# A change to a kernel

A Trainium2 kernel in Tile. Each change is traced through the code before it is run; then its result is given, and at the end why.

## The inputs

From the reference program:

~~~python
D_MODEL = 1024
BATCH = 1
SEQ = 256
DEPTH = 1
HEAD_DIM = 64
GRID_W = 64
NA_HEADS = 8
NA_WIN_ROWS = 8
NA_WIN_COLS = 16
NA_QCOL_BLOCK = 16
NA_KCOL_BLOCK = NA_QCOL_BLOCK + NA_WIN_COLS
DIL_CONFIGS = ((128, 1), (512, 4), (2048, 16))
DIL_HEADS_PER_GROUP = 4
DIL_N_GROUPS = len(DIL_CONFIGS)
DIL_QBLOCK = 64
ROT_DIM = HEAD_DIM // 4
ROPE_THETA = 500000.0
NA_WIDTH = NA_HEADS * HEAD_DIM
DIL_WIDTH = DIL_N_GROUPS * DIL_HEADS_PER_GROUP * HEAD_DIM
DIL_OUT_WIDTH = DIL_HEADS_PER_GROUP * HEAD_DIM
IN_WIDTH = 3 * NA_WIDTH + 3 * DIL_WIDTH + 2 * D_MODEL
PEER_HEADS = 8
PEER_NKEYS = 128
PEER_NEXPERTS = PEER_NKEYS * PEER_NKEYS
PEER_QDIM = 256
PEER_TOPK = 16
PEER_CHUNK = 256
PLE_DIM = 256
RMS_EPS = 1e-6
CHUNK = 64
Q_BLOCK = 128
MIX_WIDTH = D_MODEL
POOL_WIDTH = MIX_WIDTH // 2
POOL_WINDOWS = (2, 4, 8, 16)
POOL_GROUPS = len(POOL_WINDOWS)
POOL_GROUP_DIM = POOL_WIDTH // POOL_GROUPS
ATTN_WIDTH = MIX_WIDTH - POOL_WIDTH
DIFF_HEAD_DIM = 64
D_FF = 2816
EPS = 1e-6
def setup_inputs(seed=0):
    out = dict(first_inputs(seed))
    for name, value in second_inputs(seed + 1).items():
        if name != "x":
            out[name + "_2"] = value
    return out
def setup_inputs(seed=0):
    import zlib
    import numpy as np
    out = dict(_drawn_inputs(seed))
    spreads = {}
    factors = {'qk_norm_na': 3.072,
     'qk_norm_dil': 3.832,
     'norm_ple': 5.058,
     'lambda_q1_2': 2.919,
     'conv_b_2': 5.147,
     'pool_scale_2': 2.752,
     'attn_norm_g_2': 3.005,
     'norm_ffn_g_2': 3.534}
    for name, (base, spread) in spreads.items():
        noise = np.random.default_rng([zlib.crc32(name.encode()), seed]).standard_normal(out[name].shape)
        drawn = base * np.exp(spread * noise) if base else spread * noise
        out[name] = jnp.asarray(drawn.astype(out[name].dtype))
    for name, factor in factors.items():
        out[name] = (out[name] * factor).astype(out[name].dtype)
    return out
~~~

## The kernel

This version passes the check below. Parts that the changes do not touch are left out, as marked.

~~~python
from contextlib import ExitStack, contextmanager
import numpy as np
import concourse.bass as bass
import concourse.tile as tile
from concourse import mybir
from concourse._compat import with_exitstack
F32 = mybir.dt.float32
F32R = mybir.dt.float32r
F16 = mybir.dt.float16
BF = mybir.dt.bfloat16
I32 = mybir.dt.int32
U32 = mybir.dt.uint32
AF = mybir.ActivationFunctionType
OP = mybir.AluOpType
AX = mybir.AxisListType
PSUM = bass.MemoryType.PSUM
P = 128
S = 256
D = 1024
KD = D // P
# ... lines 21 to 23 left out
TOPK = 16
NROUTE = 48
NFIRST = 112
# ... lines 27 to 29 left out
TMIX = 3
# ... lines 31 to 34 left out
PD = 1
PE_ = 2
PF = 1
D0 = 1
D1 = 2
D2 = 2
D3 = 2
DP = 1
ROWAT = 1
# ... lines 44 to 59 stand in the diff
C_ID, C_BONE, C_INVF = 0, 128, 256
N_CONST = 257
ROW = [TOPK // (r + 1) for r in range(TOPK)]
OFF = [sum(ROW[:r]) for r in range(TOPK)]
NCAND = sum(ROW)
class HL:
    def __init__(self, hi, lo):
        self.hi, self.lo = hi, lo
    def __getitem__(self, i):
        return HL(self.hi[i], self.lo[i])
class Stream:
    def __init__(self, ctx, tc, nc, units, raw_bufs=4, part_bufs=3):
        self.tc, self.nc, self.units = tc, nc, units
        self.raw_bufs, self.ahead = raw_bufs, part_bufs - 1
        self.raw_pool = ctx.enter_context(tc.tile_pool(name="wraw", bufs=raw_bufs))
        self.part_pools = [ctx.enter_context(tc.tile_pool(name="wpart", bufs=part_bufs))]
        self.raw, self.part = {}, {}
        self.product = None
        self.loaded = self.split_to = self.used = 0
    def extend(self, ctx, bufs):
        self.part_pools.append(ctx.enter_context(self.tc.tile_pool(name="wpart2", bufs=bufs)))
        self.ahead += bufs
    def pieces(self, i, w):
        return [slice(0, w)] if i else [slice(0, w // 2), slice(w // 2, w)]
    def load(self, n):
        while self.loaded < min(n, len(self.units)):
            src = self.units[self.loaded]
            w = src.shape[1]
            r = self.raw_pool.tile([P, 1024], F32, name="wr", tag="wr")
            for c in self.pieces(self.loaded, w):
                self.nc.sync.dma_start(r[:, c], src[:, c])
            self.raw[self.loaded] = (r, w)
            self.loaded += 1
    def split(self, n):
        while self.split_to < min(n, len(self.units)):
            i = self.split_to
            self.load(i + 1)
            r, w = self.raw.pop(i)
            pool = self.part_pools[i % len(self.part_pools)]
            hi = pool.tile([P, 1024], F32R, name="wh", tag="wh")
            lo = pool.tile([P, 1024], F32R, name="wl", tag="wl")
            for c in self.pieces(i, w):
                self.last = [self.nc.scalar.activation(hi[:, c], r[:, c], AF.Copy).ins,
                             self.nc.vector.tensor_tensor(lo[:, c], r[:, c], hi[:, c].bitcast(F32), op=OP.subtract).ins]
            self.part[i] = HL(hi, lo)
            self.split_to += 1
            self.load(self.split_to + self.raw_bufs)
# ... lines 107 to 112 left out
    def get(self, ahead=None):
        i = self.used
        self.split(i + 1 + (self.ahead if ahead is None else ahead))
        self.used += 1
        return self.part.pop(i)
class Background:
    def __init__(self, stream):
        self.stream = stream
        self.jobs = []
        self.width = 1
    def add(self, gen):
        self.jobs.append(gen)
    def step(self, n=1):
        for _ in range(n):
            done = []
            for job in self.jobs[:self.width]:
                try:
                    with self.stream.first():
                        next(job)
                except StopIteration:
                    done.append(job)
            self.jobs = [j for j in self.jobs if j not in done]
    def drain(self):
        while self.jobs:
            self.step()
class Order:
# ... lines 139 to 143 left out
    def edge(self, after, before):
        info = mybir.DependencyInfo(mybir.DependencyClass.NoSync, mybir.DependencyReason.DATA)
        self.tc.add_manual_dep(after, before.name, info, reason="order")
# ... lines 147 to 168 left out
def pause(n):
    for _ in range(n):
        yield
def run(gen):
    for _ in gen:
        pass
@with_exitstack
def block_kernel(ctx, tc, nc, a, out, dbg=None):
    TT, TS, STT, ACT = nc.vector.tensor_tensor, nc.vector.tensor_scalar, nc.vector.scalar_tensor_tensor, nc.scalar.activation
    MM = nc.tensor.matmul
    def debug(name, ap):
        if dbg is not None and name in dbg:
            nc.sync.dma_start(dbg[name], ap)
    cst = ctx.enter_context(tc.tile_pool(name="cst", bufs=1))
    keep = ctx.enter_context(tc.tile_pool(name="keep", bufs=1))
    pmm = ctx.enter_context(tc.tile_pool(name="pmm", bufs=2, space=PSUM))
    ptr = ctx.enter_context(tc.tile_pool(name="ptr", bufs=2, space=PSUM))
    def even(pool, shape, name, dtype=F32, bufs=None):
        t = pool.tile([P, 512 // (4 if dtype in (F32, U32) else 2)], dtype, name=name, **({} if bufs is None else {"bufs": bufs}))
        n = int(np.prod(shape))
        v = t[:, :n]
        if len(shape) > 1:
            v = v.rearrange("p (a b) -> p a b", a=shape[0])
        return v
# ... lines 193 to 197 left out
    ident = cst.tile([P, P], F32, name="ident")
    nc.scalar.dma_start(ident, a["con"][:, :P])
    load_x(0)
    small = cst.tile([P, N_SMALL], F32, name="small")
# ... lines 202 to 215 left out
    cst.tile([P, 32], F32, name="room")
# ... lines 217 to 239 left out
    st = Stream(ctx, tc, nc, units, raw_bufs=4, part_bufs=3)
# ... lines 241 to 243 left out
    bg = Background(st)
    order = Order(tc, nc)
    hT = HL(keep.tile([P, KD, S], F32R, name="h_hi"), keep.tile([P, KD, S], F32R, name="h_lo"))
    def mm3(o, l, r, start, stop):
        MM(o, lhsT=l.hi, rhs=r.hi, start=start, stop=False)
        MM(o, lhsT=l.hi, rhs=r.lo, start=False, stop=False)
        st.product = MM(o, lhsT=l.lo, rhs=r.hi, start=False, stop=stop).ins
    def split(dst, src):
        ins = ACT(dst.hi, src, AF.Copy)
        TT(dst.lo, src, dst.hi.bitcast(F32), op=OP.subtract)
        return ins
    def even_odd(ap):
        return ap.rearrange("p (t n) -> p n t", t=2)
    def in_order(ap):
        return ap.rearrange("p (n t) -> p n t", t=2)
    def rms_rstd(pool, small_pool=None):
        if small_pool is not None or isinstance(pool, type):
            own = small_pool or pool
            ss, rstd = own.tile([P, 2, 2], F32, name="ss"), own.tile([P, 2], F32, name="rstd")
        else:
            ss, rstd = even(pool, (2, 2), "ss"), even(pool, (2,), "rstd")
# ... lines 265 to 276 left out
    class Norm:
# ... lines 278 to 298 left out
        def rest(self):
            self.transposes(1, 1)
            self.evacuate(1)
    def token_row(pool, rstd, ordered=False):
        dg = pool.tile([P, 2, P], F32, name="dg", bufs=1)
        for t in range(2):
            TS(dg[:, t, :], ident, rstd[:, t:t + 1], None, op0=OP.mult)
        p = ptr.tile([P, S], F32, name="row", tag="mm")
        MM(p, lhsT=ones, rhs=dg, start=True, stop=True)
        row = pool.tile([P, S], F32, name="row", bufs=1)
        if ordered:
            ACT(in_order(row), even_odd(p), AF.Copy)
        else:
            ACT(row, p, AF.Copy)
        return row
    def rescale(pool, row, dst, bufs=2):
        for k in range(0, KD, 2):
            r = pool.tile([P, 2, S], F32, name="rsc", bufs=bufs)
            TT(r, hT.hi[:, k:k + 2, :].bitcast(F32), hT.lo[:, k:k + 2, :].bitcast(F32), op=OP.add)
            TT(r, r, row[:, None, :].to_broadcast([P, 2, S]), op=OP.mult)
            split(dst[:, k:k + 2, :], r)
            yield
    def feature_unit(o, w, rhs, half=None):
        for i, k in enumerate(KORDER):
            if i == HOOK and half is not None:
                half()
            mm3(o, w[:, k * P:(k + 1) * P], rhs[:, k, :], i == 0, i == KD - 1)
    def new_acc():
        return [pacc.tile([P, 512], F32, name=f"acc{i}") for i in range(4)]
    def token_unit(acc, w, lhs, k, first, last):
        for t in range(2):
            for n in range(2):
                mm3(acc[2 * t + n], lhs[:, k, t * P:(t + 1) * P], w[:, n * 512:(n + 1) * 512], first, last)
    def finish(acc, lhs_k, add, norm=None, tokens_first=False):
        if norm is not None:
            order.begin()
        ws = [st.get(len(lhs_k) - 1 - i) for i in range(len(lhs_k))]
        quarters = [(t, n) for t in range(2) for n in range(2)] if tokens_first else [(t, n) for n in range(2) for t in range(2)]
        for b, (t, n) in enumerate(quarters):
            for i, w in enumerate(ws):
                l, k = lhs_k[i]
                mm3(acc[2 * t + n], l[:, k, t * P:(t + 1) * P], w[:, n * 512:(n + 1) * 512], False, i == len(ws) - 1)
            add(t, n)
            if len(st.part_pools) > 1:
                st.split(st.used + max(1, b))
            elif b in (1, 3):
                st.split(st.used + b // 2 + 1)
            if norm is not None and b:
                if b == 3:
                    norm.evacuate(0, slice(EARLY, 4))
# ... lines 349 to 360 stand in the diff
            c = slice(n * 512, (n + 1) * 512)
            TT(x[:, t, c], x[:, t, c], acc[2 * t + n], op=OP.add)
        return add
    with ExitStack() as ph:
        big = ph.enter_context(tc.tile_pool(name="b1", bufs=1))
        norm = Norm(G_MIX, second=ptr)
        for n in range(2):
            for t in range(2):
                if (t, n) != (1, 1):
                    norm.transposes(t, n)
            if n == 0:
                norm.evacuate(0)
# ... lines 373 to 375 left out
        mask = big.tile([P, 2, 512], BF, name="mask")
        with tc.tile_pool(name="mraw", bufs=1) as nr:
# ... lines 378 to 380 left out
            raw = nr.tile([P, P], F32, name="bones_raw")
            nc.sync.dma_start(raw, a["con"][:, C_BONE:C_BONE + P])
            ACT(bones, raw, AF.Copy)
        tiny = ph.enter_context(tc.tile_pool(name="t1", bufs=2))
        tiny.tile([P, 24], F32, name="room")
        wk = ph.enter_context(tc.tile_pool(name="w1", bufs=2))
# ... lines 387 to 393 left out
        psc = banks.enter_context(tc.tile_pool(name="psc", bufs=2, space=PSUM))
        def head_norm(raw, sq, dst, g0, rope):
            ss = ptr.tile([P, 2, S], F32, name="tr", tag="mm")
            MM(ss, lhsT=bones, rhs=sq.hi, start=True, stop=False)
            MM(ss, lhsT=bones, rhs=sq.lo, start=False, stop=True)
            yield
            rs = wk.tile([P, 2, S], F32, name="rs")
            ACT(rs, ss, AF.Ln, scale=1.0 / 64, bias=eps)
# ... lines 402 to 412 left out
        def scores():
            return psc.tile([P, 1024], F32, name="sc")
        def dilated(cj):
            yield from pause(PA)
            both = [scores() for _ in range(2)]
            ins = []
# ... lines 419 to 421 left out
            for qt in range(2):
                q = slice(qt * P, (qt + 1) * P)
                for g in range(3):
                    for h, sc in enumerate(both):
                        row = slice(64 * h, 64 * h + 64)
# ... lines 427 to 431 left out
            rest = [dilated_rest(2 * cj + h, sc) for h, sc in enumerate(both)]
# ... lines 433 to 435 left out
        def dilated_rest(j, sc):
            po, cj = 64 * (j % 2), j // 2
            row = slice(po, po + 64)
            mx = tiny.tile([P, 8], F32, name="mx")
            nc.vector.tensor_reduce(mx[:, 0:2], sc.rearrange("p (a b) -> p a b", a=2), axis=AX.X, op=OP.max)
            TS(mx[:, 2:4], mx[:, 0:2], -0.125, None, op0=OP.mult)
            pr = wk.tile([P, 2, 512], F32, name="pr", tag="pr")
# ... lines 443 to 466 left out
        def neighbourhood(hp):
            bias = wk.tile([P, 4, S], F32, name="pr", tag="pr")
# ... lines 469 to 471 left out
            sc = scores()
            ins = []
# ... lines 474 to 480 left out
            pr = bias.rearrange("p a b -> p (a b)")
            STT(pr, sc, 0.125, pr, op0=OP.mult, op1=OP.add)
            mx = tiny.tile([P, 12], F32, name="mxn")
# ... lines 484 to 508 left out
        for i, (c, n) in enumerate(((512, 512), (1024, 256), (0, 512))):
            ps = scores()
            per = 1024 // n
            for kk in range(KD // per):
# ... lines 513 to 519 left out
                if i == 0 and kk == 1:
                    rstd = rms_rstd(wk, tiny)
# ... lines 522 to 529 left out
        bg.width = WIDTH[0]
        late = ()
        for i in range(10):
            ps = pmm.tile([P, 2, S], F32, name="mm", tag="mm")
# ... lines 534 to 538 left out
            raw = wk.tile([P, 2, S], F32, name="raw", bufs=3)
# ... lines 540 to 543 left out
            split(sq, sf)
            if i < 6:
                cj, g = divmod(i, 3)
                jobs = [dilated(cj)] if g == 2 else []
                late = heads(raw, sq, qkd[:, :, 2 * g + cj, :], QK_DIL, True, jobs)
            else:
                late = heads(raw, sq, qka[:, :, i - 6, :], QK_NA, False, [neighbourhood(i - 6)])
        for i in range(8):
            ps = pmm.tile([P, 2, S], F32, name="mm", tag="mm")
            for j in range(2):
                feature_unit(ps[:, j, :], st.get(), hP)
                if i == 0 and j == LJ:
                    run(late)
                bg.step(STEPS[1])
            ACT(gates[:, 2 * i:2 * i + 2, :], ps, AF.Copy)
        bg.drain()
        banks.close()
        banks = ExitStack()
        pacc = banks.enter_context(tc.tile_pool(name="pacc", bufs=1, space=PSUM))
        with tc.issue_after(neighbourhood.last.ins):
            for i in range(4):
                ACT(gates[:, i::4, :], gates[:, i::4, :], AF.Sigmoid)
        def branch(c):
            w = st.get()
            ps = pmm.tile([P, 2, S], F32, name="mm", tag="mm")
            for k in range(4):
                mm3(ps[:, 0, :], w[:, k * P:(k + 1) * P], o_na[:, k, :], k == 0, k == 3)
            for k in range(2):
                mm3(ps[:, 1, :], w[:, (4 + k) * P:(5 + k) * P], o_dil[:, k, :], k == 0, k == 1)
            m = wk.tile([P, 2, S], F32, name="mg")
            TT(m, ps, gates[:, c::8, :], op=OP.mult)
            ms = wk.tile([P, S], F32, name="ms")
            TT(ms, m[:, 0, :], m[:, 1, :], op=OP.add)
            split(mT[:, c, :], ms)
        acc = new_acc()
        for k in range(TAIL):
            branch(k)
        for k in range(KD - TAIL):
            branch(k + TAIL)
            token_unit(acc, st.get(), mT, k, k == 0, False)
# ... lines 584 to 589 stand in the diff
        G = big.tile([P, NFIRST, S], F32, name="G")
        sel = big.tile([P, S // 4, 4, 4], F16, name="sel")
        iota2 = big.tile([P, NKEY, 2], F16, name="iota2")
        nc.gpsimd.iota(iota2, pattern=[[1, NKEY], [0, 2]], base=0, channel_multiplier=0, allow_small_or_imprecise_dtypes=True)
        work = G[:, 40:, :].rearrange("p a b -> p (a b)")
        used = [0]
        def scratch(n, shape=None, dtype=F32):
            v = work[:, used[0]:used[0] + n]
            used[0] += n
            if dtype != F32:
                v = v.bitcast(dtype)
            if shape is not None:
# ... lines 602 to 604 left out
        class Scratch:
            @staticmethod
            def tile(shape, dtype, name, bufs=1):
                return scratch(int(np.prod(shape[1:])) // (2 if dtype == BF else 1), tuple(shape[1:]) if len(shape) > 2 else None, dtype)
        qT = scratch(16 * S, (16, S))
        sS = [scratch(16 * NKEY, (16, NKEY)) for _ in range(2)]
# ... lines 611 to 613 left out
        vs = [scratch(256, (8, 2, TOPK)) for _ in range(2)]
        ixs = [scratch(256, (8, 2, TOPK), U32) for _ in range(2)]
        cand = scratch(8 * NCAND, (8, NCAND))
        fx = scratch(128, (2, TOPK, 8), F16)
        sc = scratch(128, (8, TOPK))
# ... lines 619 to 628 left out
        assert used[0] <= 72 * S
# ... lines 630 to 651 left out
        bg.width = 1
        for i in range(8):
            ps = pmm.tile([P, 2, S], F32, name="mm", tag="mm")
            for j in range(2):
# ... lines 656 to 658 left out
                else:
                    feature_unit(ps[:, j, :], st.get(0), hT, norm.rest)
                    rstd = rms_rstd(Scratch)
# ... lines 662 to 729 left out
        def gate_group(g, n):
# ... lines 731 to 742 left out
            for part, lo, hi in ((G, 0, NFIRST), (G2, NFIRST, NKEY)):
                m = min(max(n, lo), hi)
                if m > lo:
                    STT(part[:, :m - lo, sl], gates[:, lo:m], 1.0 / GSCALE, part[:, :m - lo, sl], op0=OP.mult, op1=OP.mult)
                if m < hi:
                    ACT(part[:, m - lo:, sl], gates[:, m:hi], AF.Copy, scale=1.0 / GSCALE)
        def slot(i):
            return G[:, i, :] if i < NFIRST else G2[:, i - NFIRST, :]
        done = 0
        for i in range(NKEY):
            ps = pacc.tile([P, 512], F32, name=f"acc{i % 6 - 2}") if i % 6 > 1 else pmm.tile([P, 512], F32, name="mm", tag="mm")
            ps = ps[:, :S]
            feature_unit(ps, st.get(), hP if i < 8 else hT)
            if i == 0:
                scores(7)
                for t in range(2):
                    bg.add(routing(t))
            if i == 2:
                for d, r in ((hT.hi, hP.hi), (hT.lo, hP.lo)):
                    ACT(d, r.bitcast(F32), AF.Copy)
            if i == 7:
                normed.close()
                G2 = ph.enter_context(tc.tile_pool(name="G2", bufs=1)).tile([P, NKEY - NFIRST, S], F32, name="G2")
            n = 4 * done
            if n:
                ge = wk.tile([P, S], F32, name="ge")
                ACT(ge[:, :n], ps[:, :n], AF.Gelu)
                TT(slot(i)[:, :n], slot(i)[:, :n], ge[:, :n], op=OP.mult)
            if n < S:
                ACT(slot(i)[:, n:], ps[:, n:], AF.Gelu)
            if i < NROUTE:
                bg.step(USTEP)
            else:
                bg.drain()
                goal = min(S // 4, (i + 1 - NROUTE) * (S // 4) // (NKEY - 3 - NROUTE))
                while done < goal:
                    gate_group(done, i + 1)
                    done += 1
        acc = new_acc()
        held = []
        for i in range(NKEY):
            if i % 2 == 0:
                av = wk.tile([P, 2, 2, S], F32R, name="av", tag="act")
                av = HL(av[:, 0], av[:, 1])
# ... lines 787 to 792 stand in the diff
        finish(acc, held, add_to_x(acc), norm)
        debug("x2", x)
# ... lines 795 to 847 stand in the diff
        pp = big.tile([P, 4, 512], F32, name="pp")
        def embed():
            praw = big.tile([P, 2, S], F32, name="praw")
            nc.sync.dma_start(praw, a["p"])
            pT = HL(big.tile([P, 2, S], F32R, name="p_h"), big.tile([P, 2, S], F32R, name="p_l"))
            split(pT, praw)
            wp = [st.get(1), st.get(1)]
            for i in range(4):
                t, n = divmod(i, 2)
                ps = pmm.tile([P, 512], F32, name="pp", tag="mm")
                for k in range(2):
                    mm3(ps, pT[:, k, t * P:(t + 1) * P], wp[k][:, n * 512:(n + 1) * 512], k == 0, k == 1)
                ACT(pp[:, i, :], ps, AF.Copy)
        acc = new_acc()
        sg = big.tile([P, 4, 512], F32, name="sg")
        rstd = None
        def begin():
            nonlocal rstd
# ... lines 866 to 872 stand in the diff
            TT(sg[:, i, :], sg[:, i, :], pp[:, i, :], op=OP.mult)
            TT(x[:, t, c], x[:, t, c], sg[:, i, :], op=OP.add)
        norm2 = Norm(G_MIX2, ordered=True)
        token_stage(acc, hT, range(KD), add, norm2, {0: begin, 3: embed}, TPLE)
        debug("x3", x)
    with ExitStack() as ph:
        big = ph.enter_context(tc.tile_pool(name="b4", bufs=1))
        wk = ph.enter_context(tc.tile_pool(name="w4", bufs=2))
        qk = big.tile([P, 2, 4, S], F32, name="qk")
        vp = big.tile([P, 2, 2, 512], F32, name="vp")
        mix = HL(big.tile([P, KD, S], F32R, name="mx_h"), big.tile([P, KD, S], F32R, name="mx_l"))
        def rope(raw, dst):
            r2 = wk.tile([P, 2, S], F32, name="r2")
            nc.vector.stream_shuffle(r2, raw, [i ^ 16 for i in range(32)])
            r1 = wk.tile([P, 2, S], F32, name="r1")
            TT(r1, raw, trig[:, 0:1, :].to_broadcast([P, 2, S]), op=OP.mult)
            TT(r2, r2, trig[:, 1:2, :].to_broadcast([P, 2, S]), op=OP.mult)
            TT(dst, r1, r2, op=OP.add)
        def differential(h):
            yield from pause(D0)
            base = psc.tile([P, 2, 512], F32, name="sc")
            ins = []
            for qt in range(2):
                e = P * (qt + 1)
                sc = base[:, :, qt * P:qt * P + e]
                for n in range(2):
                    po = 64 * n
                    ins.append(MM(sc[:, n, :], lhsT=qk[po:po + 64, 0, h, qt * P:(qt + 1) * P], rhs=qk[po:po + 64, 1, h, :e], start=qt == 0, stop=False))
            for qt in range(2):
                for n in range(2):
# ... lines 903 to 923 stand in the diff
            for kt in range(2):
                nc.tensor.transpose(p[:, 1 + kt, :], attn[1][:, 0, kt * P:(kt + 1) * P], ident)
            yield
            aT = wk.tile([P, 3, P], F32, name="aT")
            ACT(aT, p, AF.Copy)
            yield from pause(1 + D2)
            po_ = ptr.tile([P, 2, P], F32, name="tro", tag="mm")
            hc = slice(h * P, (h + 1) * P)
            MM(po_[:, 0, :], lhsT=aT[:, 0, :], rhs=vp[:, 0, 0, hc], start=True, stop=True)
            for kt in range(2):
                MM(po_[:, 1, :], lhsT=aT[:, 1 + kt, :], rhs=vp[:, 0, kt, hc], start=kt == 0, stop=kt == 1)
            yield
            s2 = even(wk, (4,), "s2")
            on = wk.tile([P, 2, P], F32, name="on")
            for qt in range(2):
                ACT(on[:, qt, :], po_[:, qt, :], AF.Square, accum_out=s2[:, qt:qt + 1])
            TS(s2[:, 0:2], s2[:, 0:2], 1.0 / P, EPS, op0=OP.mult, op1=OP.add)
            nc.gpsimd.tensor_tensor(s2[:, 2:4], s2[:, 0:2], mhalf, op=OP.pow)
            for qt in range(2):
                TS(on[:, qt, :], po_[:, qt, :], s2[:, 2 + qt:3 + qt], None, op0=OP.mult)
            yield from pause(1 + D3)
            p = ptr.tile([P, S], F32, name="trx", tag="mm")
# ... lines 946 to 1031 stand in the diff
        big = ph.enter_context(tc.tile_pool(name="b5", bufs=1))
        wk = ph.enter_context(tc.tile_pool(name="w5", bufs=2))
        fg = big.tile([P, D], F32, name="fg")
        nc.sync.dma_start(fg, a["final_g"].partition_broadcast(P))
        acc = new_acc()
        def up(j, g):
            ps = (ptr if j else pmm).tile([P, 1, S], F32, name="up", tag="mm")
            first = g == 0 and j == 0
            feature_unit(ps[:, 0, :], st.get(0 if first else None), hT, norm.rest if first else None)
            return ps[:, 0, :]
        def gated(g, pair):
            ys = []
            for j, ps in enumerate(pair):
                ct = j * NPAIR + g
                taps = [small[:, CONV_W + 3 * ct + i:CONV_W + 3 * ct + i + 1] for i in range(3)]
                u = wk.tile([P, S], F32, name=f"u{j}")
                TT(u, ps, row, op=OP.mult)
                y = wk.tile([P, S], F32, name=f"y{j}")
                ACT(y, u, AF.Identity, scale=taps[2], bias=small[:, CONV_B + ct:CONV_B + ct + 1])
                STT(y[:, 1:], u[:, :S - 1], taps[1], y[:, 1:], op0=OP.mult, op1=OP.add)
                STT(y[:, 2:], u[:, :S - 2], taps[0], y[:, 2:], op0=OP.mult, op1=OP.add)
                ys.append(y)
# ... lines 1054 to 1056 left out
            TT(even_odd(sm), in_order(sl), in_order(ys[1]), op=OP.mult)
            f = HL(wk.tile([P, 1, S], F32R, name="f_h", bufs=4), wk.tile([P, 1, S], F32R, name="f_l", bufs=4))
            split(f[:, 0, :], sm)
            return f
        pair, fs = None, []
        for g in range(NPAIR):
            one = up(0, g)
            if g == 0:
                rstd = rms_rstd(wk)
            if g == 1:
                row = token_row(wk, rstd, True)
            if g:
                fs.append(gated(g - 1, pair))
            pair = one, up(1, g)
# ... lines 1071 to 1076 left out
        held = [(f, 0) for f in fs[NPAIR - TAIL:]]
        order.close()
        ss = even(big, (2, 2), "ss_out")
        rstd = even(big, (2,), "rstd_out")
        ys = [wk.tile([P, D], F32, name="yo") for _ in range(2)]
        def add(t, n):
            add_to_x(acc)(t, n)
            c = slice(n * 512, (n + 1) * 512)
            junk = wk.tile([P, 512], BF, name="junk")
            ACT(junk, x[:, t, c], AF.Square, scale=1.0 / 32, accum_out=ss[:, t, n:n + 1])
            TT(ys[t][:, c], x[:, t, c], fg[:, c], op=OP.mult)
            if n == 0:
                return
            TS(ss[:, t, 0:1], ss[:, t, 0:1], ss[:, t, 1:2], EPS, op0=OP.add, op1=OP.add)
            nc.gpsimd.tensor_tensor(rstd[:, t:t + 1], ss[:, t, 0:1], mhalf[:, 0:1], op=OP.pow)
            for i in range(2) if t else ():
                TS(ys[i][:, :512], ys[i][:, :512], rstd[:, i:i + 1], None, op0=OP.mult)
                ACT(ys[i][:, 512:], ys[i][:, 512:], AF.Identity, scale=rstd[:, i:i + 1])
                for c in (slice(0, 512), slice(512, D)):
                    nc.sync.dma_start(out[i][:, c], ys[i][:, c])
        finish(acc, held, add, tokens_first=True)
        debug("x5", x)
    banks.close()
EVEN_ODD = np.concatenate([np.arange(0, S, 2), np.arange(1, S, 2)])
ROPE = np.tile(np.concatenate([np.arange(16) + o for o in (0, 32, 16, 48)]), 2)
# ... lines 1102 to 1104 left out
def _blocks(w, c=S):
    n, k = w.shape[1], 1024 // c
    return w.reshape(KD // k, k, P, n // c, c).transpose(3, 0, 2, 1, 4).reshape(n // c * (KD // k), P, k * c)
def _per_partition(v):
    return np.asarray(v).reshape(-1, P).T
def _arrays(i):
# ... lines 1111 to 1114 left out
    sp = np.split(w, np.cumsum([512, 512, 512, 768, 768, 768]), axis=1)
    qd, kd, qa, ka = (_cols(sp[i]) for i in (3, 4, 0, 1))
    pairs = [(qd[2 * g + c], kd[2 * g + c]) for c in range(2) for g in range(3)] + [(qa[c], ka[c]) for c in range(4)]
    d["w_q"] = np.stack([t for pair in pairs for t in pair])
    d["w_v"] = np.concatenate([_blocks(sp[5][:, :512], 512), _blocks(sp[5][:, 512:]), _blocks(sp[2], 512)])
    d["w_g"] = _cols(sp[6])
    d["w_br"] = np.concatenate([_cols(f["w_branch_na"][0]), _cols(f["w_branch_dil"][0])], axis=2)
    d["w_out"] = f["w_out"][0].reshape(KD, P, D)
    d["w_query"] = _cols(f["peer_w_query"][0])
    d["sub_keys"] = f["peer_sub_keys"][0].transpose(2, 0, 1)
    d["u"] = f["peer_expert_u"][0].reshape(P, P, KD, P).transpose(1, 3, 2, 0).reshape(P, P, D)
    d["v"] = f["peer_expert_v"][0].reshape(P, P, D).transpose(1, 0, 2)
    d["p"] = f["p"][0, 0][EVEN_ODD].T.reshape(2, P, S).transpose(1, 0, 2)
    d["w_ple"] = f["w_ple"][0].reshape(2, P, D)
# ... lines 1129 to 1135 stand in the diff
    d["w_down"] = f["w_down_2"][0].reshape(NPAIR, P, D)
    d["final_g"] = f["norm_final_g_2"]
    d["positions"] = f["positions_2"][0]
    d["lam"] = np.stack([f[f"lambda_{n}_2"][0] for n in ("q1", "k1", "q2", "k2")])
    cw = f["conv_w_2"][0].reshape(3, 2 * NPAIR, P).transpose(2, 1, 0).reshape(P, 6 * NPAIR)
    d["small"] = np.concatenate(
        [_per_partition(f[n]) for n in ("norm_mix", "norm_ffn", "norm_ple", "norm_mix_g_2", "norm_ffn_g_2")]
        + [np.concatenate([f[n][0], f[n][0]], axis=1).T for n in ("qk_norm_na", "qk_norm_dil")]
        + [_per_partition(f["pool_scale_2"]), _per_partition(f["attn_norm_g_2"]), cw, _per_partition(f["conv_b_2"])], axis=1)
    row, col = np.divmod(np.arange(S), 64)
    dr = row[None, :] - row[:, None] + 7
# ... lines 1147 to 1149 left out
    b = np.full((8, S, S), NEG, np.float32)
# ... lines 1151 to 1154 left out
    d["dil_mask"] = np.stack([np.concatenate([near[c], four[c, c], sixteen[c, c]], axis=1) for c in (slice(0, P), slice(P, S))], axis=1)
    d["dil_mask"] = d["dil_mask"].reshape(P, 1024).astype(np.float32)
    r = np.arange(P)
    d["chunk_mask"] = np.where(r[None, :] // 64 <= r[:, None] // 64, 0.0, NEG).astype(np.float32)
    band = np.zeros((4, S, S), np.float32)
    for g, wd in enumerate((2, 4, 8, 16)):
        for t in range(S):
            band[g, max(0, t - wd + 1):t + 1, t] = np.float32(1.0) / np.float32(min(t + 1, wd))
            band[g, t, t] -= np.float32(1.0)
    d["band"] = band[:, :, EVEN_ODD].reshape(4, 2, P, S).transpose(2, 0, 1, 3)
    inv = np.power(np.float32(500000.0), -np.arange(8, dtype=np.float32) * np.float32(2.0) / np.float32(16)).astype(np.float32)
    an = (EVEN_ODD.astype(np.float32)[None, :] * inv[:, None]).astype(np.float32)
    rot = np.zeros((P, 2, S), np.float32)
    rot[:, 0] = 1.0
    con = np.zeros((P, N_CONST), np.float32)
    con[:, C_ID:C_ID + P] = np.eye(P)
    for h in range(2):
        o = 64 * h
        con[o:o + 64, C_BONE + o:C_BONE + o + 64] = 1.0
        rot[o:o + 8, 0] = rot[o + 8:o + 16, 0] = np.cos(an)
        rot[o:o + 8, 1], rot[o + 8:o + 16, 1] = -np.sin(an), np.sin(an)
    con[:, C_INVF] = np.power(np.float32(10000.0), -(ROPE % 32 * 2).astype(np.float32) / np.float32(64)).astype(np.float32)
    con[:, C_INVF] *= np.where(ROPE < 32, -1, 1)
    d["con"], d["rot"] = con, rot
    d["rows"] = np.repeat(np.array([OFF, [0] + ROW[:-1], range(TOPK)], np.float32)[:, :, None], 8, axis=2)
    return {k: np.ascontiguousarray(v) for k, v in d.items()}
def kernel(**inputs):
# ... lines 1182 to 1188 stand in the diff
        block_kernel(tc, nc, a, out)
    r = run_bass_kernel_spmd(nc, [{f"in_{n}_dram": v for n, v in arrays.items()}], core_ids=[0])
    return r.results[0]["out_0_dram"].transpose(1, 0, 2).reshape(1, S, D)
~~~

## The check

Each version is built for the chip and then run in the instruction-level simulator with its race detector on. The run must end, and the outputs must be finite and agree with the reference within bounds. A version can fail by a data race, a semaphore race, a deadlock, NaN or inf, wrong values, a read of memory that it has not written, or a refusal by the build. The simulator fills memory that was never written with NaN and refuses most reads of bytes that still belong to an earlier tile. Tile gives a tile its slot at its first write; tiles of one tag take their slots in the order in which the code first writes them, while other ready work may be reordered; a deadlock over slots is found when the kernel is built.

## Change 1, to the kernel above

~~~diff
--- before.py
+++ after.py
@@ -44,16 +44,17 @@
 DSQ = ((0, 0),)
 EARLY = 4
 HOOK = 3
-ROW2 = 2
+ROW2 = 6
 KORDER = (0, 2, 1, 3, 4, 6, 5, 7)
 WARM = 8
 QSTEP = 2
 USTEP = 1
-STEPS = (2, 1, 2)
+STEPS = (2, 1, 2, 2)
 WIDTH = (3, 6)
 MIX_ORDER = (4, 5, 6, 0, 1, 2, 3, 7)
 GSCALE = 16384.0
 NPAIR = 22
+TABLES = 16
 G_MIX, G_FFN, G_PLE, G_MIX2, G_FFN2 = 0, 8, 16, 24, 32
 QK_NA, QK_DIL, P_SCALE, A_GAIN, CONV_W, CONV_B = 40, 42, 44, 48, 52, 184
 N_SMALL = 228
@@ -349,12 +350,17 @@
                 norm.transposes(*quarters[b - 1])
                 if b == 2:
                     norm.evacuate(0, slice(0, EARLY))
-    def token_stage(acc, lhs, ks, add, norm, then={}, tail=None):
+    def token_stage(acc, lhs, ks, add, norm, then={}, tail=None, before=None):
         tail = tail or TAIL
         for i, k in enumerate(ks[:-tail]):
+            if before is not None:
+                before(k)
             token_unit(acc, st.get(0 if i in then and not i else None), lhs, k, i == 0, False)
             if i in then:
                 then[i]()
+        if before is not None:
+            for k in ks[-tail:]:
+                before(k)
         finish(acc, [(lhs, k) for k in ks[-tail:]], add, norm)
     def add_to_x(acc):
         def add(t, n):
@@ -584,6 +590,60 @@
         norm = Norm(G_FFN)
         finish(acc, [(mT, k) for k in range(KD - TAIL, KD)], add_to_x(acc), norm)
         debug("x1", x)
+    tab = ctx.enter_context(tc.tile_pool(name="early", bufs=1))
+    trig = tab.tile([P, 2, S], F32, name="trig")
+    lam = even(tab, (8,), "lam")
+    lamc, ag = lam[:, 3:4], lam[:, 4:8]
+    lam_init = 0.8 - 0.6 * float(np.exp(-0.0))
+    cmb = even(tab, (P,), "cmb", BF)
+    def make_tables(room):
+        used = [0]
+        def temp(n):
+            used[0] += n
+            return room[:, used[0] - n:used[0]]
+        invf, posi, ang, rnd, wrap = temp(1), temp(S).bitcast(I32), temp(S), temp(S), temp(S)
+        lamr, lj, cm = temp(S).rearrange("p (a b) -> p a b", a=4), temp(64), temp(P)
+        nc.sync.dma_start(invf, a["con"][:, C_INVF:])
+        nc.sync.dma_start(posi, a["positions"].partition_broadcast(P))
+        nc.sync.dma_start(lamr, a["lam"].rearrange("a b -> (a b)").partition_broadcast(P))
+        nc.sync.dma_start(cm, a["chunk_mask"])
+        yield
+        nc.vector.tensor_copy(ang, posi)
+        yield
+        TS(ang, ang, invf, None, op0=OP.mult)
+        yield
+        TS(rnd, ang, float(np.float32(1.0 / (2.0 * np.pi))), None, op0=OP.mult)
+        TS(rnd, rnd, 12582912.0, None, op0=OP.add)
+        yield
+        TS(rnd, rnd, -12582912.0, None, op0=OP.add)
+        rest = 2.0 * np.pi
+        for bits in (3, 11, 19, None):
+            c = rest if bits is None else np.floor(rest * 2.0 ** (bits + 2)) / 2.0 ** (bits + 2)
+            rest -= c
+            STT(ang, rnd, -float(np.float32(c)), ang, op0=OP.mult, op1=OP.add)
+            yield
+        TS(rnd, ang, float(np.pi / 2), None, op0=OP.add)
+        TS(wrap, rnd, 3.1415925, -float(2 * np.pi), op0=OP.is_gt, op1=OP.mult)
+        yield
+        TT(rnd, rnd, wrap, op=OP.add)
+        yield
+        for i, r in enumerate((rnd, ang)):
+            TS(r, r, 3.1415925, -3.1415925, op0=OP.min, op1=OP.max)
+            yield
+        for i, r in enumerate((rnd, ang)):
+            ACT(trig[:, i, :], r, AF.Sin)
+        yield
+        for i in range(2):
+            STT(lj, lamr[:, 2 * i, :], 1.0, lamr[:, 2 * i + 1, :], op0=OP.mult, op1=OP.mult, accum_out=lam[:, i:i + 1])
+        yield
+        exp = ACT(lam[:, 0:2], lam[:, 0:2], AF.Exp)
+        yield
+        TT(lam[:, 2:3], lam[:, 0:1], lam[:, 1:2], op=OP.subtract)
+        TS(lam[:, 3:4], lam[:, 2:3], lam_init, None, op0=OP.add)
+        TS(ag, small[:, A_GAIN:A_GAIN + 4], 1.0 - lam_init, None, op0=OP.mult)
+        nc.vector.tensor_copy(cmb, cm)
+        with tc.issue_after(exp.ins):
+            nc.scalar.preload_act_table_set("sigmoid_and_others")
     with ExitStack() as ph:
         big = ph.enter_context(tc.tile_pool(name="b2", bufs=1))
         wk = ph.enter_context(tc.tile_pool(name="w2", bufs=2))
@@ -787,6 +847,9 @@
                 split(av, G[:, i:i + 2, :] if i < NFIRST else G2[:, i - NFIRST:i + 2 - NFIRST, :])
             if i < NKEY - TAIL:
                 token_unit(acc, st.get(), av, i % 2, i == 0, False)
+                if i == TABLES:
+                    bg.add(make_tables(G[:, :TABLES - 1, :].rearrange("p a b -> p (a b)")))
+                bg.step()
             else:
                 held.append((av, i % 2))
         norm = Norm(G_PLE, second=pmm)
@@ -795,53 +858,11 @@
     st.extend(ctx, 3)
     tables = ExitStack()
     tab = tables.enter_context(tc.tile_pool(name="tables", bufs=1))
-    trig = tab.tile([P, 2, S], F32, name="trig")
-    lam = even(tab, (4,), "lam")
-    lamc = lam[:, 3:4]
-    lam_init = 0.8 - 0.6 * float(np.exp(-0.0))
-    cmb = even(tab, (P,), "cmb", BF)
     band = tab.tile([P, 4, 2, S], F32, name="band")
     pw = tab.tile([P, 4, P], F32, name="pw")
-    def make_tables():
-        invf = even(tab, (1,), "invf")
-        nc.sync.dma_start(invf, a["con"][:, C_INVF:])
-        posi = tab.tile([P, S], I32, name="posi")
-        nc.sync.dma_start(posi, a["positions"].partition_broadcast(P))
-        ang = tab.tile([P, S], F32, name="ang")
-        nc.vector.tensor_copy(ang, posi)
-        TS(ang, ang, invf, None, op0=OP.mult)
-        rnd = tab.tile([P, S], F32, name="rnd")
-        TS(rnd, ang, float(np.float32(1.0 / (2.0 * np.pi))), None, op0=OP.mult)
-        TS(rnd, rnd, 12582912.0, None, op0=OP.add)
-        TS(rnd, rnd, -12582912.0, None, op0=OP.add)
-        rest = 2.0 * np.pi
-        for bits in (3, 11, 19, None):
-            c = rest if bits is None else np.floor(rest * 2.0 ** (bits + 2)) / 2.0 ** (bits + 2)
-            rest -= c
-            STT(ang, rnd, -float(np.float32(c)), ang, op0=OP.mult, op1=OP.add)
-        wrap = tab.tile([P, S], F32, name="wrap")
-        TS(rnd, ang, float(np.pi / 2), None, op0=OP.add)
-        TS(wrap, rnd, 3.1415925, -float(2 * np.pi), op0=OP.is_gt, op1=OP.mult)
-        TT(rnd, rnd, wrap, op=OP.add)
-        for i, r in enumerate((rnd, ang)):
-            TS(r, r, 3.1415925, -3.1415925, op0=OP.min, op1=OP.max)
-            sin = ACT(trig[:, i, :], r, AF.Sin)
-        debug("trig", trig)
-        lamr = tab.tile([P, 4, 64], F32, name="lamr")
-        nc.sync.dma_start(lamr, a["lam"].rearrange("a b -> (a b)").partition_broadcast(P))
-        lj = even(tab, (64,), "lj")
-        for i in range(2):
-            STT(lj, lamr[:, 2 * i, :], 1.0, lamr[:, 2 * i + 1, :], op0=OP.mult, op1=OP.mult, accum_out=lam[:, i:i + 1])
-        ACT(lam[:, 0:2], lam[:, 0:2], AF.Exp)
-        TT(lam[:, 2:3], lam[:, 0:1], lam[:, 1:2], op=OP.subtract)
-        TS(lam[:, 3:4], lam[:, 2:3], lam_init, None, op0=OP.add)
-        cm = tab.tile([P, P], F32, name="cm")
-        nc.sync.dma_start(cm, a["chunk_mask"])
-        nc.vector.tensor_copy(cmb, cm)
+    def load_tables():
         nc.sync.dma_start(band, a["band"])
         nc.sync.dma_start(pw, a["pool_w"])
-        with tc.issue_after(sin.ins):
-            nc.scalar.preload_act_table_set("sigmoid_and_others")
     with ExitStack() as ph:
         big = ph.enter_context(tc.tile_pool(name="b3", bufs=1))
         wk = ph.enter_context(tc.tile_pool(name="w3", bufs=2))
@@ -866,7 +887,7 @@
             order.end()
             norm.rest()
             rstd = rms_rstd(wk)
-            make_tables()
+            load_tables()
         def add(t, n):
             i, c = 2 * t + n, slice(n * 512, (n + 1) * 512)
             ACT(sg[:, i, :], acc[i], AF.Sigmoid, scale=rstd[:, t:t + 1])
@@ -903,21 +924,22 @@
                     ins.append(MM(base[:, n, 2 * qt * P:(2 * qt + 1) * P], lhsT=identb, rhs=cmb, start=False, stop=qt == 1))
             order.in_turn(ins)
             yield
-            attn = []
-            for qt in range(2):
-                e = P * (qt + 1)
-                sc = base[:, :, qt * P:qt * P + e]
-                mx = even(wk, (8,), "mxd")
-                nc.vector.tensor_reduce(mx[:, 0:2], sc, axis=AX.X, op=OP.max)
-                TS(mx[:, 2:4], mx[:, 0:2], -0.125, None, op0=OP.mult)
-                pr = wk.tile([P, 2, e], F32, name=f"prd{qt}")
+            attn = [wk.tile([P, 2, P * (qt + 1)], F32, name=f"prd{qt}") for qt in range(2)]
+            scs = [base[:, :, qt * P:qt * P + P * (qt + 1)] for qt in range(2)]
+            mx = even(wk, (16,), "mxd")
+            for qt in range(2):
+                nc.vector.tensor_reduce(mx[:, 2 * qt:2 * qt + 2], scs[qt], axis=AX.X, op=OP.max)
+            TS(mx[:, 4:8], mx[:, 0:4], -0.125, None, op0=OP.mult)
+            for qt in range(2):
                 for n in range(2):
-                    ACT(pr[:, n, :], sc[:, n, :], AF.Exp, scale=0.125, bias=mx[:, 2 + n:3 + n], accum_out=mx[:, 4 + n:5 + n])
-                nc.vector.reciprocal(mx[:, 6:8], mx[:, 4:6])
-                TT(mx[:, 7:8], mx[:, 7:8], lamc, op=OP.mult)
-                TS(pr[:, 1, :], pr[:, 1, :], mx[:, 7:8], None, op0=OP.mult)
-                STT(pr[:, 0, :], pr[:, 0, :], mx[:, 6:7], pr[:, 1, :], op0=OP.mult, op1=OP.subtract)
-                attn.append(pr)
+                    i = 2 * qt + n
+                    ACT(attn[qt][:, n, :], scs[qt][:, n, :], AF.Exp, scale=0.125, bias=mx[:, 4 + i:5 + i], accum_out=mx[:, 8 + i:9 + i])
+            yield
+            nc.vector.reciprocal(mx[:, 12:16], mx[:, 8:12])
+            for qt in range(2):
+                pr, r0, r1 = attn[qt], mx[:, 12 + 2 * qt:13 + 2 * qt], mx[:, 13 + 2 * qt:14 + 2 * qt]
+                TS(pr[:, 1, :], pr[:, 1, :], r1, lamc, op0=OP.mult, op1=OP.mult)
+                STT(pr[:, 0, :], pr[:, 0, :], r0, pr[:, 1, :], op0=OP.mult, op1=OP.subtract)
             yield from pause(1 + D1)
             p = ptr.tile([P, 3, P], F32, name="tra", tag="mm")
             nc.tensor.transpose(p[:, 0, :], attn[0][:, 0, :], ident)
@@ -946,86 +968,91 @@
             for qt in range(2):
                 nc.tensor.transpose(p[:, qt * P:(qt + 1) * P], on[:, qt, :], ident)
             yield
-            of = wk.tile([P, S], F32, name="of")
-            TS(even_odd(of), in_order(p), small[:, A_GAIN + h:A_GAIN + h + 1], 1.0 - lam_init, op0=OP.mult, op1=OP.mult)
-            split(mix[:, 4 + h, :], of)
+            hi, lo = (even_odd(m[:, 4 + h, :]) for m in (mix.hi, mix.lo))
+            ACT(hi, in_order(p), AF.Identity, scale=ag[:, h:h + 1])
+            STT(lo, in_order(p), ag[:, h:h + 1], hi.bitcast(F32), op0=OP.mult, op1=OP.subtract)
         def pooling(g):
+            yield from pause(g)
             p = ptr.tile([P, S], F32, name="trp", tag="mm")
             for t in range(2):
                 MM(p, lhsT=vp[:, 1, t, g * P:(g + 1) * P], rhs=band[:, g, t, :], start=t == 0, stop=t == 1)
             yield
-            dT = wk.tile([P, S], F32, name="dT")
+            dT = wk.tile([P, S], F32, name="dT", bufs=4)
             ACT(dT, p, AF.Copy)
             yield from pause(1 + DP)
             p = ptr.tile([P, S], F32, name="trq", tag="mm")
             MM(p, lhsT=pw[:, g, :], rhs=dT, start=True, stop=True)
             yield
-            of = wk.tile([P, S], F32, name="of")
-            TS(of, p, small[:, P_SCALE + g:P_SCALE + g + 1], None, op0=OP.mult)
-            split(mix[:, g, :], of)
-        def token_block(then={}):
-            ps = pmm.tile([P, 2, S], F32, name="mm", tag="mm")
+            scale = small[:, P_SCALE + g:P_SCALE + g + 1]
+            ACT(mix.hi[:, g, :], p, AF.Identity, scale=scale)
+            STT(mix.lo[:, g, :], p, scale, mix.hi[:, g, :].bitcast(F32), op0=OP.mult, op1=OP.subtract)
+        def value_block(then={}, hold=()):
+            ps = [pmm.tile([P, 512], F32, name="mm", tag="mm") for _ in range(2)]
             for k in range(KD):
-                if k % 4 == 0:
-                    w = st.get(0 if k in then else None)
+                if k % 2 == 0:
+                    w = st.get(0 if k in hold else None)
                 for t in range(2):
-                    hk = hT[:, k, t * P:(t + 1) * P]
-                    wc = w[:, k % 4 * S:(k % 4 + 1) * S]
-                    MM(ps[:, t, :], lhsT=hk.hi, rhs=wc.hi, start=(k == 0 and t == 0), stop=False)
-                    MM(ps[:, t, :], lhsT=hk.hi, rhs=wc.lo, start=False, stop=False)
-                    st.product = MM(ps[:, t, :], lhsT=hk.lo, rhs=wc.hi, start=False, stop=k == 7 and t == 1).ins
-                if k in then and then[k] is not None:
+                    mm3(ps[t], hT[:, k, t * P:(t + 1) * P], w[:, k % 2 * 512:(k % 2 + 1) * 512], k == 0, k == KD - 1)
+                if k in then:
                     then[k]()
-                if k % 4 == 3:
+                if k % 2:
                     bg.step(STEPS[2])
             return ps
-        def to_values(which, c, ps):
+        def to_values(which, ps):
             for t in range(2):
-                ACT(vp[:, which, t, c * S:(c + 1) * S], ps[:, t, :], AF.Identity, scale=rstd[:, t:t + 1])
+                ACT(vp[:, which, t, :], ps[t], AF.Identity, scale=rstd[:, t:t + 1])
         def begin2():
             nonlocal rstd
             norm2.rest()
             rstd = rms_rstd(wk)
         def rows2():
+            nonlocal row2
+            row2 = token_row(wk, rstd, True)
+        def columns2():
             nonlocal rstd
-            row = token_row(wk, rstd, True)
             p = ptr.tile([P, 2, P], F32, name="trr", tag="mm")
             for t in range(2):
-                nc.tensor.transpose(p[:, t, :], row[:, t * P:(t + 1) * P], ident)
+                nc.tensor.transpose(p[:, t, :], row2[:, t * P:(t + 1) * P], ident)
             rstd = even(wk, (2,), "rstdn")
             nc.vector.tensor_copy(rstd, p[:, :, 0])
-            TT(trig, trig, row[:, None, :].to_broadcast([P, 2, S]), op=OP.mult)
+            TT(trig, trig, row2[:, None, :].to_broadcast([P, 2, S]), op=OP.mult)
+        row2 = None
+        made = set()
+        def making(job, k):
+            yield from job
+            made.add(k)
+        def before(k):
+            bg.step(STEPS[3])
+            while k not in made:
+                bg.step()
         bg.width = WIDTH[1]
-        ps0 = token_block({0: None, HOOK - 1: begin2})
+        ps = value_block({HOOK - 1: begin2, ROW2: rows2}, (0, HOOK - 1))
         banks.close()
         banks = ExitStack()
         psc = banks.enter_context(tc.tile_pool(name="psc", bufs=2, space=PSUM))
-        ps1 = token_block({ROW2: rows2})
-        to_values(0, 0, ps0)
-        to_values(0, 1, ps1)
         for h in range(4):
-            ps = pmm.tile([P, 2, S], F32, name="mm", tag="mm")
+            pair = pmm.tile([P, 2, S], F32, name="mm", tag="mm") if h else psc.tile([P, 2, 2, S], F32, name="sc")[:, 0]
             for j in range(2):
-                feature_unit(ps[:, j, :], st.get(), hT)
+                feature_unit(pair[:, j, :], st.get(), hT)
+                if h == 0 and j == 0:
+                    columns2()
+                    to_values(0, ps)
                 bg.step(STEPS[2])
             raw = wk.tile([P, 2, S], F32, name="raw", bufs=3)
-            ACT(raw, ps, AF.Copy)
+            ACT(raw, pair, AF.Copy)
             rope(raw, qk[:, :, h, :])
-            bg.add(differential(h))
-        to_values(1, 0, token_block())
-        bg.add(pooling(0))
-        bg.add(pooling(1))
-        to_values(1, 1, token_block())
-        bg.add(pooling(2))
-        bg.add(pooling(3))
-        bg.drain()
+            bg.add(making(differential(h), 4 + h))
+        to_values(1, value_block())
+        for g in range(4):
+            bg.add(making(pooling(g), g))
         banks.close()
         banks = ExitStack()
         pacc = banks.enter_context(tc.tile_pool(name="pacc", bufs=1, space=PSUM))
         debug("mix", mix.hi.bitcast(F32))
         acc = new_acc()
         norm = Norm(G_FFN2, ordered=True)
-        token_stage(acc, mix, MIX_ORDER, add_to_x(acc), norm, tail=TMIX)
+        token_stage(acc, mix, MIX_ORDER, add_to_x(acc), norm, tail=TMIX, before=before)
+        assert not bg.jobs
         debug("x4", x)
     tables.close()
     with ExitStack() as ph:
@@ -1129,7 +1156,7 @@
     d["w_ple_gate"] = f["w_ple_gate"][0].reshape(KD, P, D)
     w2 = f["w_in_2"][0]
     d["w2_qk"] = _cols(w2[:, 512:1536].reshape(D, 8, P)[:, :, ROPE + np.arange(P) // 64 * 64].reshape(D, D)).reshape(2, 4, P, D).transpose(1, 0, 2, 3).reshape(8, P, D)
-    d["w2_vp"] = np.concatenate([_blocks(w2[:, 1536:]), _blocks(w2[:, :512])])
+    d["w2_vp"] = np.concatenate([_blocks(w2[:, 1536:], 512), _blocks(w2[:, :512], 512)])
     d["pool_w"] = f["pool_w_2"][0].transpose(1, 0, 2)
     d["w_o"] = f["w_o_2"][0].reshape(KD, P, D)
     d["w_up"] = _cols(f["w_up_2"][0])
@@ -1182,7 +1209,7 @@
     import concourse.bacc as bacc
     from concourse.bass_utils import run_bass_kernel_spmd
     arrays = _arrays(inputs)
-    nc = bacc.Bacc("TRN2", target_bir_lowering=False, num_devices=1)
+    nc = bacc.Bacc("TRN2", target_bir_lowering=False, num_devices=1, dynamic_dma_scratch_size=4096)
     a = {n: nc.dram_tensor(f"in_{n}_dram", v.shape, mybir.dt.from_np(v.dtype), kind="ExternalInput").ap() for n, v in arrays.items()}
     out = nc.dram_tensor("out_0_dram", (2, P, D), F32, kind="ExternalOutput").ap()
     with tile.TileContext(nc) as tc:
~~~

### Trace

1. Hunks in the diff's order.
 - Constants: `ROW2` becomes 6, `STEPS` gains a fourth entry, `TABLES = 16`.
 - `token_stage` calls an optional `before(k)`.
 - A lasting SBUF pool `early` holds `trig`, `lam`, `cmb`. `make_tables(room)` becomes a generator.
 - The V loop adds that job with `G[:, :15, :]` as room and steps it.
 - The old `make_tables` goes; `load_tables` keeps `band` and `pw`.
 - `differential`: joint `mx` of 16, an extra yield, new last stage.
 - `pooling`: staggered, `dT` with 4 buffers.
 - `value_block` holds two `pmm` banks. `rows2` is split into `rows2` and `columns2`. The h = 0 pair sits in `psc`.
 - The drain gives way to `before`.
 - Host: `w2_vp` in blocks of 512, DMA scratch 4096.

2. Is the room free? At i = 16, `split(av, G[:, i:i + 2, :]...)` reads slots 16 and 17; slots 0 to 15 were read for i = 0 to 14. The room is slots 0 to 14, 3840 columns. The temps take 1 + 4·256 + 256 + 64 + 128 = 1473. Later trips read only rising slots (18, 19, ... and then G2). The DMA writes overlap earlier reads of the same tile G, a write after read that Tile orders. Offsets are multiples of 4 bytes, so the I32 view is aligned. `lamr` ends at column 1281, before `lj`. No overlap.

3. Is every table made before its use? The job starts with the step at i = 16 and has about 18 yields; one `bg.step()` follows each i below NKEY − TAIL. The previous jobs are gone through `bg.drain()` in the U loop. It therefore finishes near i = 35. Writes: `trig` by two Sin, `lam[:, 0:2]` by accum_out then Exp, `lam[:, 3:4]` by TS, `ag` from `small`, `cmb` from `cm`. `lamc` and `ag` are views of the same `lam` tile, columns 3 and 4 to 7. The arithmetic of range reduction has the old order. The rebinding of `tab` does not matter, as the generator never names it.

4. Act tables: the preload follows `exp.ins` by `issue_after`. Sin and Exp both lie before it, and the V loop's ACT work is Copy, which every set holds. The body of `first()` is left out; it wraps jobs as before.

5. `value_block` data. `_blocks(w, 512)` reshapes to (4, 2, P, 1, 512) and gives four units, k = 2u and 2u+1 side by side. The code takes a unit at even k and slices `k % 2 * 512`. Unit counts 4, 8, 4 equal the old 2+2, 8, 2+2. Each `ps[t]` is 512 fp32, one bank, start at k = 0 and stop at k = 7, so each bank has one group. First block: k = 0 and k = 2 use `get(0)`; `begin2` at k = 2 completes `hT` for k ≥ 4, before k = 4 reads it; `rows2` at k = 6 reads `rstd` set at k = 2.

6. Can two held `pmm` banks starve `norm2.rest`? Both are first written at k = 0, and their readers (`to_values`) come at h = 0. Lines 278 to 298 are left out. The calls show `second=ptr` once and `second=pmm` once, so the default, used by `Norm(G_MIX2, ordered=True)`, is probably neither. The rest also runs before `banks.close()` removes pacc, which suits pacc as the default. This stays unproven and is the main open risk. `token_row` uses `ptr`, which is free there.

7. h = 0: banks are pmm 2, ptr 2, psc 2 × 4 KiB = 4, eight in all. The pair is `[:, 0]` of a [P,2,2,S] tile, 2 KiB in one bank. j = 1's start clears only bits; j = 0's group is complete, and its data stays. `columns2` comes after j = 0 and before `rope`, so `trig` is scaled once and before use. `to_values(0, ps)` then frees both pmm banks before h = 1 first writes one. `rstd` is by then the natural-order column that the old code used. PE reaches the transposes without needing a pmm slot.

8. `differential` indices: qt 0 gives maxima 0,1, biases 4,5, sums 8,9, reciprocals 12,13; qt 1 gives 2,3 / 6,7 / 10,11 / 14,15. `TS(... r1, lamc ...)` has two fp32 pointer scalars, which the Trainium skill's page on DVE scalar operands allows since they share a dtype. One PSUM tensor input per Vector instruction throughout. λ enters once.

9. Last stage: `hi` is `even_odd` of mix, element (n,t) at t·128+n, from p[2n+t]; this equals the old mapping. ACT rounds to F32R; `STT(lo, in_order(p), ag, hi.bitcast(F32))` subtracts it: PSUM in0, SBUF in1, SBUF out, legal. The bitcast of a stepped view keeps 4-byte elements. The pooling form is the same with `scale`. Both write all 256 columns.

10. Steps by hand. One job takes 16 `next` calls: pause 1, base 2, exp 3, reciprocals 4, transposes 7, aT 8, output 11, norm 12, last transpose 15, end 16. After h, each later h gives 4 steps and the second value block 8. So jobs 0 and 1 end; job 2 stands at 12 and job 3 at 8. Job 3's base was read at call 3, so `banks.close()` strands no psc user. Live jobs: two plus four pools = 6 = `WIDTH[1]`.

11. Slots over `ptr` (2): step C writes trx(2), po_(3), trp2. The third waits on a reader of an earlier one: the `hi`/`lo` writes into `mix`, or the `on` reads; neither needs a later ptr tile. With `dT` at 4 buffers, no trp reader waits on a trq. `aT` (2 buffers): po_(h) at 11 precedes aT(h+2) at 16. `prd` has the same margin. No cycle appears.

12. `before`: MIX_ORDER minus 3 is 4,5,6,0,1; then 2,3,7. Each call loops until `k in made`, and `made.add` follows the job's last write. The same `next` raises StopIteration, so the job leaves the list in that step. After k = 7 all eight are made and `assert not bg.jobs` holds. Reads of `mix[:, k]` thus come after their writes in the code, where Tile sees them.

13. Space: `early` adds 2048 + 512 + 512 bytes in the b2 phase, against 12 KiB taken from the DMA scratch. In b4 the old temporaries leave. The printed DMAs come from sync and scalar, and the skill's DMA page ties the SBUF descriptor rings to SWDGE only. Pool opening order against the unseen `normed` cannot be judged from the printed lines.

14. Weighing: no printed line gives a fault. The riskiest new access is the use of G's slots as scratch, closed by `if i == TABLES` with `G[:, :TABLES - 1, :]`; the riskiest wait is step 6, resting on left-out lines. The forecast is a pass, with a slot deadlock as the chief alternative.

Verdict before the run: it passes the check (chance of passing: 77 in 100).

### Result

The version passed the check. It also gave the right result on a Trainium2 chip.

## Why change 1 passed

A near version deadlocked:

~~~text
DeadlockException: Deadlock detected!
Tile dT_12336 (needed by I-12337, InstActivation from kernel.py::980) is waiting for a slot of tag 'dT' (without tag= or offset=, a tile's tag is its name) of pool 'w4' (bufs=2); all of that tag's slots are held by dT_12332, dT_12334.
Tile trx_12358 (needed by I-12359, InstMatmult from kernel.py::969) is waiting for a slot of tag 'mm' of pool 'ptr' (bufs=2); all of that tag's slots are held by trp_12326, trp_12329.
[cut]
~~~

From that version to this one:

~~~diff
--- before.py
+++ after.py
@@ -973,9 +973,10 @@
             STT(lo, in_order(p), ag[:, h:h + 1], hi.bitcast(F32), op0=OP.mult, op1=OP.subtract)
         def pooling(g):
+            yield from pause(g)
             p = ptr.tile([P, S], F32, name="trp", tag="mm")
             for t in range(2):
                 MM(p, lhsT=vp[:, 1, t, g * P:(g + 1) * P], rhs=band[:, g, t, :], start=t == 0, stop=t == 1)
             yield
-            dT = wk.tile([P, S], F32, name="dT")
+            dT = wk.tile([P, S], F32, name="dT", bufs=4)
             ACT(dT, p, AF.Copy)
             yield from pause(1 + DP)
~~~

The change was most likely to break over slots in `pooling`. `ptr` has two slots of tag 'mm', shared by `trp`, `trq`, `trx` and `po_`. Four pooling jobs run beside two `differential` jobs.

In the near version all four write `trp` in one step and `dT` in the next. The message shows the cycle:
- `dT_12336`, by its order likely group 2's, waits while `dT_12332` and `dT_12334` hold both 'dT' slots.
- The `trq` matmuls, `MM(p, lhsT=pw[:, g, :], rhs=dT, ...)`, would release those two, but in code order they come after `trx_12358` in the same tag.
- `trx_12358` waits for `trp_12326` or `trp_12329`, likely groups 2 and 3. Their reader is `ACT(dT, p, AF.Copy)`, which needs the missing `dT` slots.

With `bufs=4` each group has its own `dT` slot, so no `trp` needs a `trq` to free a `dT` slot before it can be evacuated. `yield from pause(g)` also spreads the `trp` writes over successive steps. That `bufs=4` alone would break this cycle follows from its edges, but neither line was run apart.

The deciding rule is that tiles of one tag take slots in code order. It comes from the statement of the check, and the message fits it. The near version got no program. The passing version was also right on the chip.

The trace in hindsight. The forecast was right. Step 11 decided it: "With `dT` at 4 buffers, no trp reader waits on a trq" is exactly the edge that closes the near version's cycle. It did not run the two-buffer case.

Step 3 is false in its count. It says "about 18 yields" and "near i = 35"; the generator has 15 yields, and its sixteenth call, starting at i = 16, ends it at i = 31. The conclusion stands.

Step 11's "`prd` has the same margin" is slightly off. The transposes read `prd` at call 7 of job h, and job h+2 writes it at its call 3, which is call 11 of job h. That is four calls, against five for `aT`. The conclusion stands.

Step 10's 16 calls, 12 and 8, and step 2's 1473 columns recount correctly.

Step 6 rested on left-out lines for the pool of `Norm(G_MIX2, ordered=True)`, and its "probably" was a guess. Step 13 left the opening order around `normed` open. The pass settles that neither blocks the build; it does not confirm which pool the norm uses.

To carry over. When several generator jobs share a two-slot PSUM tag, check whether the evacuation of one PSUM tile needs an SBUF slot that only a later tile of that same PSUM tag can free. Count the SBUF tag's buffers against the jobs that run in step.
